# A change to a kernel

A Trainium2 kernel in raw Bass. Each change is traced through the code before it is run; then its result is given, and at the end why.

## The inputs

From the reference program:

~~~python
D_MODEL = 1024
BATCH = 1
SEQ = 256
DEPTH = 2
D_MIX = D_MODEL
DN_HEADS = 4
DN_HEAD_DIM = 128
DN_WIDTH = DN_HEADS * DN_HEAD_DIM
DN_CONV = 4
CHUNK = 64
SC_WIDTH = D_MIX - DN_WIDTH
SC_GROUPS = 4
SC_GROUP_DIM = SC_WIDTH // SC_GROUPS
SC_CONV = 3
D_FF = ((8 * D_MODEL + 3 * 256 - 1) // (3 * 256)) * 256
W_IN_COLS = 4 * DN_WIDTH + 2 * DN_HEADS + 3 * SC_WIDTH
EPS = 1e-6
SSM_WIDTH = 512
SSM_GROUP = 16
SSM_GROUPS = SSM_WIDTH // SSM_GROUP
SSM_STATE = 64
LOG_DT_MIN = math.log(1e-3)
LOG_DT_MAX = math.log(1e-1)
ATTN_HEADS = 8
HEAD_DIM = 64
ATTN_WIDTH = ATTN_HEADS * HEAD_DIM
Q_BLOCK = 128
D_FF_2 = 2816
FFN_RES = 0.5
N_SUB = 3
RMS_EPS = 1e-6
IN_WIDTH = SSM_WIDTH + 3 * ATTN_WIDTH + ATTN_HEADS + 2 * D_MODEL
_drawn_inputs = setup_inputs
def setup_inputs(seed=0):
    out = dict(first_inputs(seed))
    for name, value in second_inputs(seed + 1).items():
        if name != "x":
            out[name + "_2"] = value
    return out
def setup_inputs(seed=0):
    import zlib
    import numpy as np
    out = dict(_drawn_inputs(seed))
    spreads = {}
    factors = {'dn_norm_g': 4.811,
     'sc_norm_g': 3.056,
     'norm2_g': 2.866,
     'final_norm_g': 2.678,
     'mod_b_2': 2.916,
     'norm_pre_2': 4.31,
     'norm_post_2': 5.662,
     'ssm_a_re_2': 64.0,
     'ssm_a_im_2': 25.024,
     'ssm_log_dt_2': 200.0,
     'ssm_b_re_2': 34.872,
     'ssm_b_im_2': 34.504,
     'ssm_c_re_2': 200.0,
     'ssm_c_im_2': 200.0}
    for name, (base, spread) in spreads.items():
        noise = np.random.default_rng([zlib.crc32(name.encode()), seed]).standard_normal(out[name].shape)
        drawn = base * np.exp(spread * noise) if base else spread * noise
        out[name] = __import__('jax').numpy.asarray(drawn.astype(out[name].dtype))
    for name, factor in factors.items():
        out[name] = (out[name] * factor).astype(out[name].dtype)
    return out
~~~

## The kernel

This version passes the check below. Parts that the changes do not touch are left out, as marked.

~~~python
from contextlib import ExitStack
import numpy as np
import concourse.bass as bass
from concourse import mybir
F32 = mybir.dt.float32
F32R = mybir.dt.float32r
ALU = mybir.AluOpType
ACT = mybir.ActivationFunctionType
AX = mybir.AxisListType
P = 128
T = 256
TT = T // P
D = 1024
DT = D // P
LAYERS = 2
EPS = 1e-6
HEADS, HD = 4, 128
TAPS, STAPS = 4, 3
AH, AD = 8, 64
SG, SN, SP_ = 32, 16, 64
ST = SG * SP_ // P
FT = 2816 // P
MODT = 72
BIG = 1e30
ROUND = 12582912.0
# ... lines 26 to 32 stand in the diff
        if 2 * j + 2 < FT:
            out.append(("gu", 2 * j + 2))
        out.append(("down", j))
        if 2 * j + 3 < FT:
            out.append(("gu", 2 * j + 3))
    return out
FIRST = (
# ... lines 40 to 45 left out
    + ffn_order()[:8] + [("grow", 0)] + ffn_order()[8:] + [("acc", 0)]
# ... lines 47 to 56 stand in the diff
    + ffn_order()[:8] + [("grow", 2)] + ffn_order()[8:] + [("post", 2)]
)
def with_mod(steps):
    def room(s):
        if s[2:] == ("down", FT // 2 - 1):
# ... lines 62 to 73 stand in the diff
    return out + [(s[0], s[1], "modsum", 0)]
# ... lines 75 to 79 left out
def numbered():
    n = dict(split=0, pair=0, stat=0, turn=0, bank=0, row=0, h=0, g=0, gt=0, sq=0, x=0, y=0, mod=0)
    out = []
    for B, L, kind, i in STEPS:
# ... lines 84 to 89 left out
        n["bank"] += 3 if kind in ("acc", "post") else 0
# ... lines 91 to 97 stand in the diff
        n["y"] += 4 if kind == "post" else 0
    return out, n
NUMBERED, TOTAL = numbered()
AT = {(B, L, kind, i): n for B, L, kind, i, n in NUMBERED}
def columns(sizes):
    at, out = 0, {}
    for name, n in sizes:
        out[name] = (at, at + n)
        at += n
    return out, at
P1, N1 = columns([("norm1", 8), ("norm2", 8), ("conv", 12 * TAPS), ("sconv", 4 * STAPS), ("dn_g", 1), ("sc_g", 4),
                  ("w_ba", 8 * 8), ("dt_bias", 4), ("a_log", 4), ("mod_b", MODT)])
P2, N2 = columns([("pre", 24), ("post", 24), ("w_f", 8 * 8), ("f_b", 8), ("a_re", ST), ("a_im", ST), ("log_dt", ST),
                  ("d", 4), ("b_re", 4 * P), ("b_im", 4 * P), ("c_re", ST * 32), ("c_im", ST * 32)])
# ... lines 112 to 118 stand in the diff
        def ps(name, shape):
            return ctx.enter_context(nc.psum_tensor(name, shape, F32))
        def sem(name):
            return ctx.enter_context(nc.semaphore(name))
# ... lines 123 to 133 left out
        sq = sb("sq", [P, 2, 2 * T])
# ... lines 135 to 144 left out
        crow = sb("crow", [P, D])
        csil = sb("csil", [P, 2, DT])
        mx = sb("mx", [P, MXN])
        stream = [ps(f"stream{i}", [P, 2, T]) for i in range(2)]
        work = [ps(f"work{i}", [P, 512]) for i in range(4)]
        stat = ps("stat", [P, 512])
        turned = ps("turned", [P, 512])
        def view(tensor, cols, name, lo, hi):
            a, b = cols[name]
            return tensor[:, a + lo:(b if hi is None else a + hi)]
        def c_(name, lo=0, hi=None):
            return view(con, PC, name, lo, hi)
        def p1_(L, name, lo=0, hi=None):
            return view(par1[:, L, :], P1, name, lo, hi)
        def p2_(L, name, lo=0, hi=None):
            return view(par2[:], P2, name, lo, hi)
# ... lines 161 to 169 left out
        ident, triu, ones = c_("ident"), c_("triu"), c_("ones")
# ... lines 171 to 191 left out
        sm = carve(A["small"], [("ba", 16), ("ap", 8), ("tb", 8), ("beta", 8), ("hb", 8), ("ab", 8), ("ln", 8),
# ... lines 193 to 214 stand in the diff
            sem(n) for n in "bank_done ss_done half_done root_done xs_done pe_turn pe_row row_done".split())
        (s_pe_stat, s_sq_done, s_hf_done, s_hhi_done, s_hlo_done, s_gate_th, s_hid_done,
# ... lines 217 to 220 left out
         s_conv_done, s_th_done, s_silu_done, s_qk_sqrt, s_qk_ready, s_pe_kk, s_lt_done, s_qk_done,
# ... lines 222 to 228 stand in the diff
            x_done y_scaled mod_sb c_th csil_done pe_crow crow_done glu_done dve_self act_self pe_ba ba_ap act_ap gates_done
            pe_gc gc_sb dd_done act_eg pe_grow dpre egr_done dec_done decm_done pool_db pe_brow
# ... lines 231 to 242 stand in the diff
                chunks.append(("mod", n["mod"] + 1))
# ... lines 244 to 247 left out
        chunk_of_unit = [c for c, (kind, _) in enumerate(chunks) if kind == "split" for _ in range(2)]
        chunk_of_mod = [c for c, (kind, _) in enumerate(chunks) if kind == "mod"]
        def evacuated(e, *step):
            p = AT[step]["pair"]
            e.wait_ge(banks[p % 2], p // 2 + 1)
# ... lines 253 to 261 left out
        def _(sp):
            sp.dma_start(con[:], const_in).then_inc(con_in, 16)
            sp.dma_start(x[:], x_in).then_inc(x_ld, 16)
            sp.dma_start(par1[:], p1_in).then_inc(p1_ld, 16)
            for c in range(len(chunks)):
                if c >= RAWS:
                    kind, n = chunks[c - RAWS]
                    if kind == "mod":
                        sp.wait_ge(s_mod_used, 2 * n)
                    else:
                        sp.wait_ge(s_lo_ready, n)
# ... lines 273 to 278 stand in the diff
                    sp.dma_start(par2[:], p2_in[:, 1, :]).then_inc(p2_ld, 16)
            for j in range(4):
                sp.wait_ge(s_x_done, TOTAL["x"] - 4 + j + 1)
                sp.dma_start(chunk(out, j), chunk(x, j)).then_inc(stored, 16)
            sp.wait_ge(stored, 16 * 4)
        @block.tensor
        def _(pe):
            mm, tr = nc.tensor.matmul, nc.tensor.transpose
# ... lines 287 to 326 left out
            for B, L, kind, i, n in NUMBERED:
# ... lines 328 to 382 left out
                elif kind == "crow":
                    pe.wait_ge(s_csil_done, 1)
                    for half, dst in enumerate((turned, work[3])):
                        for j in range(4):
                            kt = 4 * half + j
                            last = mm(dst[:, j * P:(j + 1) * P], csil[:, 1, kt:kt + 1].to_broadcast([P, P]), ident,
                                      start=True, stop=True)
# ... lines 390 to 395 stand in the diff
                            kt = 4 * (q % 2) + j
# ... lines 397 to 498 left out
                elif kind in ("scnorm", "headnorm"):
                    for j, dst in enumerate((stat, turned) if kind == "scnorm" else (work[2], work[3])):
                        pe.wait_ge(s_sq_done, n["sq"] + j + 1)
                        mm(dst[:], ones, sq[:, j % 2, :], start=True, stop=True).then_inc(s_pe_stat, 1)
                elif kind == "flog":
                    pe.wait_ge(s_hf_done, n["h"])
                    for c in range(TT):
                        for kt in range(DT):
                            last = mm(turned[:, c * 8:c * 8 + 8], hf[:, kt, c * P:(c + 1) * P],
# ... lines 508 to 515 stand in the diff
                            h = 2 * j + e
                            mm(work[j][:, e * T:(e + 1) * T], s2["lf"][:, h:h + 1].to_broadcast([P, P]), triu_ones,
                               start=True, stop=False, skip_group_check=True)
# ... lines 519 to 545 stand in the diff
# ... lines 546 to 548 left out
                elif kind == "head":
                    hp, e = i // 2, i % 2
                    rows = slice(64 * e, 64 * e + 64)
# ... lines 552 to 570 left out
        def _(act):
            f = nc.scalar.activation
            links = [0]
            def link(ins):
                links[0] += 1
                ins.then_inc(s_act_self, 1)
                act.wait_ge(s_act_self, links[0])
# ... lines 578 to 607 left out
            def round_g(g, slot):
                act.wait_ge(s_hid_done, g + 1)
                f(g_hi[:, slot, :], hid[:, g % 2, :], ACT.Copy).then_inc(s_ghi_done, 1)
# ... lines 611 to 614 left out
            for B, L, kind, i, n in NUMBERED:
# ... lines 616 to 734 left out
                elif kind == "coef" and i == 0:
                    t = s2
                    act.wait_ge(p2_ld, 16 * (L + 1))
                    f(t["dt"], p2_(L, "log_dt"), ACT.Exp).then_inc(s_dt_done, 1)
                elif kind == "coef" and i == 2:
# ... lines 740 to 742 left out
                    f(t["sn"], t["ph"], ACT.Sin, scale=6.2831850).then_inc(s_co_act, 1)
                elif kind == "pair" and B == 2 and i < 8:
                    dst = (u2, q2, k2, v2)[i // 2]
# ... lines 746 to 767 stand in the diff
                    link(f(s2["ab"], s2["ab"], ACT.Exp, scale=-1.0))
                    f(s2["ln"], s2["ab"], ACT.Ln, bias=1.0).then_inc(s_f_act, 1)
                elif kind == "vtok":
                    for c in range(TT):
                        act.wait_ge(s_pe_vt, 2 * L + c + 1)
                        f(vt[:, c, :], work[c][:], ACT.Copy).then_inc(s_vt_sb, 1)
# ... lines 774 to 798 left out
        def _(dve):
            v = nc.vector
            links = [0]
            def link(ins):
                links[0] += 1
                ins.then_inc(s_dve_self, 1)
                dve.wait_ge(s_dve_self, links[0])
# ... lines 806 to 814 left out
            def low_h(n, t, first=0):
                dve.wait_ge(s_hhi_done, n["h"] + t - first + 1)
                v.tensor_tensor(h_lo[:, t, :], hf[:, t, :], h_hi[:, t, :].bitcast(F32), ALU.subtract)\
                    .then_inc(s_hlo_done, 1)
            def inverse_root(n, t):
                dve.wait_ge(s_ss_done, 4 * n["stat"] + 2 * t + 1)
                v.tensor_scalar(half_ms[:, t:t + 1], ss[:, 2 * t:2 * t + 1], 1.0 / D, EPS, ALU.mult, ALU.add)\
# ... lines 822 to 835 stand in the diff
            dve.wait_ge(con_in, 16)
            link(v.scalar_tensor_tensor(csil[:, 0, :], csil[:, 0, :], 1.0, c_("c"), ALU.add, ALU.mult))
            v.tensor_scalar(csil[:, 1, :], csil[:, 0, :], 0.5, None, ALU.mult).then_inc(s_csil_done, 1)
            dve.wait_ge(x_ld, 16)
            dve.wait_ge(p1_ld, 16)
            for B, L, kind, i, n in NUMBERED:
# ... lines 842 to 916 left out
                    link(v.scalar_tensor_tensor(sm["sp"], sm["ap"], 0.0, sm["ln"], ALU.max, ALU.add))
# ... lines 918 to 1068 left out
                        ins = v.scalar_tensor_tensor(s2["B"][:, eight], modv[:, L, sub, 2, :], 1.0 if sub == 1 else 0.5,
                                                     p2_(L, "post")[:, eight], ALU.mult, ALU.mult)
# ... lines 1071 to 1097 left out
                elif kind == "coef" and i == 3:
                    link(TTn(t["t1"], t["em"], t["cs"], ALU.mult))
# ... lines 1100 to 1164 stand in the diff
                elif kind == "flog":
                    dve.wait_ge(s_pe_f, L + 1)
                    v.tensor_tensor(s2["f"].rearrange("p (c n) -> p c n", c=2),
                                    turned[:, 0:16].rearrange("p (c n) -> p c n", c=2),
                                    p2_(L, "f_b").unsqueeze(1).to_broadcast([P, 2, 8]), ALU.add).then_inc(s_f_dve, 1)
                    dve.wait_ge(s_f_act, L + 1)
                    v.scalar_tensor_tensor(s2["lf"], s2["f"], 0.0, s2["ln"], ALU.min, ALU.subtract)\
                        .then_inc(s_lf_done, 1)
                elif kind == "forget":
                    for j in range(AH // 2):
# ... lines 1175 to 1180 stand in the diff
                            v.tensor_tensor(cm[:, 2 * j:2 * j + 2, cols], src[:, :, sc_],
# ... lines 1182 to 1191 left out
                        v.tensor_reduce(s2["mxn"][:, 2 * i + e:2 * i + e + 1], lg[:, i % 2, cols], AX.X, ALU.max,
                                        negate=True).then_inc(s_nm_done, 1)
# ... lines 1194 to 1197 left out
                            v.tensor_scalar(pr[:, k % 2, cols], pr[:, k % 2, cols], s2["rec"][:, 2 * k + e:2 * k + e + 1],
                                            None, ALU.mult).then_inc(s_p_norm, 1)
# ... lines 1200 to 1222 left out
        def _(pool):
            v = nc.gpsimd
            def low_g(g, slot):
                pool.wait_ge(s_ghi_done, g + 1)
                v.tensor_tensor(g_lo[:, slot, :], hid[:, g % 2, :], g_hi[:, slot, :].bitcast(F32), ALU.subtract)\
                    .then_inc(s_glo_done, 1)
            pool.wait_ge(con_in, 16)
            pool.wait_ge(p1_ld, 16)
            for B, L, kind, i, n in NUMBERED:
# ... lines 1232 to 1258 left out
                            .then_inc(s_pool_lts, 1)
# ... lines 1260 to 1287 stand in the diff
    a = {k: np.asarray(v) for k, v in inputs.items()}
# ... lines 1289 to 1292 left out
        both = np.stack([w_[:, c0:c0 + P], w_[:, c1:c1 + P]])
# ... lines 1294 to 1296 left out
    for B, L, kind, i in STEPS:
# ... lines 1298 to 1315 left out
        elif kind in ("out", "mout"):
# ... lines 1317 to 1338 left out
    same = lambda size: (idx[:, None] // size) == (idx[None, :] // size)
    masks = [same(2 * z) & ~same(z) & (idx[:, None] < idx[None, :]) for z in (1, 2, 4, 8, 16, 32, 64)]
    future = np.where(idx[None, :] > idx[:, None], BIG, 0.0)
    const = pack(PC, NC, {
        "ident": np.eye(P), "triu": (idx[:, None] <= idx[None, :]), "ones": np.ones((P, P)),
        "m": np.concatenate(masks, axis=1), "pen": np.concatenate([np.zeros((P, P)), future, future], axis=1),
        "time": np.broadcast_to(np.arange(T)[None, :], (P, T)), "c": tiles(a["c_2"][0]),
        "final": tiles(a["final_norm_g"])})
    w_in = a["w_in"]
    lo = 4 * HEADS * HD
    p1 = np.stack([pack(P1, N1, {
        "norm1": tiles(a["norm1_g"][L]), "norm2": tiles(a["norm2_g"][L]),
        "conv": a["dn_conv_w"][L].reshape(TAPS, 12, P).transpose(2, 1, 0).reshape(P, -1),
        "sconv": a["sc_conv_w"][L].reshape(STAPS, 4, P).transpose(2, 1, 0).reshape(P, -1),
        "dn_g": tiles(a["dn_norm_g"][L]), "sc_g": tiles(a["sc_norm_g"][L]),
        "w_ba": w_in[L][:, lo:lo + 8].reshape(DT, P, 8).transpose(1, 0, 2).reshape(P, -1),
# ... lines 1355 to 1358 left out
        for ut in range(4):
# ... lines 1360 to 1363 left out
    def ssm_c(c):
        out_ = np.zeros((P, ST, 32), f32)
        for st in range(ST):
            for g in range(2):
                out_[64 * g:64 * g + 64, st, 16 * g:16 * g + 16] = c[2 * st + g].T
        return out_.reshape(P, -1)
    p2 = np.stack([pack(P2, N2, {
        "pre": tiles(a["norm_pre_2"][L].reshape(-1)), "post": tiles(a["norm_post_2"][L].reshape(-1)),
        "w_f": a["mix_w_in_2"][L][:, 2048:2056].reshape(DT, P, 8).transpose(1, 0, 2).reshape(P, -1),
        "f_b": rows(a["forget_b_2"][L]), "a_re": tiles(a["ssm_a_re_2"][L].reshape(-1)),
# ... lines 1374 to 1382 stand in the diff
    out = nc.dram_tensor("out", (P, TT, D), F32, kind="ExternalOutput").ap()
# ... lines 1384 to 1386 left out
~~~

## The check

Each version is built for the chip and then run in the instruction-level simulator with its race detector on. The run must end, and the outputs must be finite and agree with the reference within bounds. A version can fail by a data race, a semaphore race, a deadlock, NaN or inf, wrong values, a read of memory that it has not written, or a refusal by the build. The simulator fills memory that was never written with NaN and refuses most reads of bytes that still belong to an earlier tile.

## Change 1, to the kernel above

~~~diff
--- before.py
+++ after.py
@@ -26,7 +26,10 @@
 UNIT = 8 * P
 RAWS = 4
 SLOTS = 4
-COEF = 5
+COEFS = [("coef", 0), ("coef", 1), ("coef", 2), ("coef", 3), ("coef", 4), ("table", 0), ("table", 1), ("coef", 5),
+         ("coef", 6), ("table", 2), ("kzero", 0), ("table", 3), ("bzero", 0), ("table", 4), ("table", 5), ("table", 6),
+         ("table", 7)]
+BLK = T // 2
 def ffn_order():
     out = [("gu", 0), ("gu", 1)]
     for j in range(FT // 2):
@@ -47,10 +50,14 @@
 )
 SECOND = (
     [("mods", 0), ("pre", 0)] + ffn_order()[:8] + [("grow", 0)]
-    + [s for i, step in enumerate(ffn_order()[8:8 + COEF]) for s in (("coef", i), step)] + ffn_order()[8 + COEF:]
+    + [s for i, step in enumerate(ffn_order()[8:8 + len(COEFS)]) for s in (COEFS[i], step)]
+    + ffn_order()[8 + len(COEFS):]
     + [("post", 0), ("pre", 1), ("pair", 0), ("flog", 0), ("pair", 1)]
-    + [s for i in range(12) for s in (("ssm", i), ("pair", 2 + i))]
-    + [("ssm", 12), ("ssm", 13), ("pair", 14), ("ssm", 14), ("ssm", 15), ("pair", 15), ("gelu", 0)]
+    + [("bu", 0), ("pair", 2), ("bu", 1), ("fwd", 0), ("pair", 3), ("rec", 0), ("pair", 4), ("back", 0)]
+    + [s for u in (1, 2, 3) for s in
+       [("pair", 3 * u + 2), ("y", u - 1), ("fwd", u)] + ([("bu", u + 1)] if u < 3 else [])
+       + [("pair", 3 * u + 3), ("rec", u), ("pair", 3 * u + 4), ("back", u)]]
+    + [("pair", 14), ("y", 3), ("gelu", 0), ("pair", 15), ("gelu", 1)]
     + [("forget", 0), ("vtok", 0)] + [s for h in range(AH) for s in (("head", h), ("glu", h))]
     + [("aout", j) for j in range(4)] + [("grow", 1)]
     + [("mout", j) for j in range(DT // 2)] + [("post", 1), ("pre", 2)]
@@ -62,12 +69,23 @@
             return 0
         if s[2] in ("level", "out"):
             return 2 if s[2:] in (("level", 2), ("level", 3), ("level", 4), ("out", 0), ("out", 1)) else 0
+        if s[0] == 2 and first[0]:
+            return {"down": 2}.get(s[2], 0)
         return ({"down": 2} if s[0] == 1 else {"down": 3, "gu": 1, "mout": 1}).get(s[2], 0)
-    n, done, seen, out = sum(room(s) for s in steps), 0, 0, []
-    for s in steps:
+    def rooms():
+        first[0], out = True, []
+        for s in steps:
+            if s[2:] == ("post", 0):
+                first[0] = False
+            out.append(room(s))
+        return out
+    first = [True]
+    sizes = rooms()
+    n, done, seen, out = sum(sizes), 0, 0, []
+    for s, size in zip(steps, sizes):
         out.append(s)
-        if room(s):
-            seen += room(s)
+        if size:
+            seen += size
             while done < (MODT // 2) * seen // n:
                 out.append((s[0], s[1], "mod", done))
                 done += 1
@@ -91,7 +109,7 @@
         n["row"] += kind == "grow"
         n["h"] += {"norm": 8, "pre": 8, "scnorm": 4, "headnorm": 4, "aout": 2}.get(
             kind, 4 if (kind, i) == ("head", AH - 1) else 0)
-        n["g"] += {"gu": 1, "gelu": 4}.get(kind, 0)
+        n["g"] += {"gu": 1, "gelu": 2}.get(kind, 0)
         n["gt"] += kind in ("gu", "glu")
         n["sq"] += {"scnorm": 2, "headnorm": 2, "qknorm": 4}.get(kind, 0)
         n["x"] += 4 if kind in ("acc", "post", "final") else 0
@@ -112,7 +130,7 @@
 PC, NC = columns([("ident", P), ("triu", P), ("ones", P), ("m", 7 * P), ("pen", 3 * P), ("time", T), ("c", 8),
                   ("final", 8)])
 MXN = 17912
-def build(nc, w, x_in, const_in, p1_in, p2_in, out):
+def build(nc, w, x_in, const_in, p1_in, p2_in, bt_in, out):
     with ExitStack() as ctx:
         def sb(name, shape, dt=F32):
             return ctx.enter_context(nc.sbuf_tensor(name, shape, dt))
@@ -193,22 +211,28 @@
                                 ("ea", 4), ("g", 8), ("gc", 16), ("eg", 8), ("ekd", 8), ("d", 8), ("bke", 8),
                                 ("sp", 8)], 160)
         Bx = carve(mx, [("u", 1024), ("q", 1024), ("k", 1024), ("v", 1024), ("sga", 2048), ("sgb", 2048),
-                        ("tab", 1536), ("arg", 512), ("rnd", 512), ("bu", 1024), ("pa", 512), ("pb", 512), ("pc", 512),
-                        ("pd", 512), ("z", 512), ("wv", 1024), ("s", 1024), ("cp", 1024), ("small", 500)], MXN)
+                        ("tab", 2048), ("cp", 2048), ("b0", 1024), ("k0", 512), ("pa", 1024), ("pb", 1024),
+                        ("wv", 1024), ("small", 500)], MXN)
         u2, q2, k2, v2, sga, sgb = (Bx[k].rearrange("p (n t) -> p n t", t=T) for k in
                                     ("u", "q", "k", "v", "sga", "sgb"))
-        tab = Bx["tab"].rearrange("p (b n) -> p b n", b=2)
-        bu, wv, sst = (Bx[k].rearrange("p (b n) -> p b n", b=2) for k in ("bu", "wv", "s"))
-        cp = Bx["cp"].rearrange("p (b s n) -> p b s n", b=2, n=32)
-        a0, b0 = columns([("u", 1024), ("q", 1024), ("k", 1024), ("v", 1024), ("sga", 2048), ("sgb", 2048)])[1], 3072
-        cm = mx[:, a0:a0 + b0].rearrange("p (h n) -> p h n", n=384)
-        G = mx[:, a0:a0 + 3072].rearrange("p (b n) -> p b n", b=3)
+        tabs = [Bx["sgb"][:, 0:1024], Bx["sgb"][:, 1024:2048], Bx["tab"][:, 0:1024], Bx["tab"][:, 1024:2048]]
+        sines, cosines = [t[:, 0:512] for t in tabs], [t[:, 512:1024] for t in tabs]
+        pa, pb, wv, b0 = (Bx[k].rearrange("p (e n) -> p e n", e=2) for k in ("pa", "pb", "wv", "b0"))
+        sst = sq
+        cp = Bx["cp"].rearrange("p (l b s n) -> p l b s n", l=2, b=2, n=32)
+        k0 = Bx["k0"].rearrange("p (u n) -> p u n", u=4)
+        bt = Bx["sga"][:, 0:1024].rearrange("p (e n) -> p e n", e=2)
+        b0t = Bx["sga"][:, 1024:2048].rearrange("p (e n) -> p e n", e=2)
+        a0 = columns([("u", 1024), ("q", 1024), ("k", 1024), ("v", 1024), ("sga", 2048), ("sgb", 2048)])[1]
+        cm = mx[:, a0:a0 + 3072].rearrange("p (h n) -> p h n", n=384)
+        ag = a0 + 5632
+        G = mx[:, ag:ag + 3072].rearrange("p (b n) -> p b n", b=3)
         a1 = a0 + 3584
         lg, pr, pt = (mx[:, a1 + 768 * j:a1 + 768 * (j + 1)].rearrange("p (b n) -> p b n", b=2) for j in range(3))
         vt = Bx["u"].rearrange("p (c n) -> p c n", c=2)
         s2 = carve(Bx["small"], [("A", 24), ("B", 24)] + [(k, 16) for k in
                    ("dt", "re", "im", "ta", "r", "em", "den", "ph", "sh", "sn", "l2", "kr", "ki", "t1", "t2", "f", "ab",
-                    "ln", "lf", "mxn", "sum", "rec", "cs")], 500)
+                    "ln", "lf", "mxn", "sum", "rec", "cs", "lr", "li", "r2", "ph2")], 500)
         (s_mods_done, s_mod_used, s_hi_ready, s_lo_ready, s_unit_done, s_bank0, s_bank1) = (
             sem(n) for n in "mods_done mod_used hi_ready lo_ready unit_done bank0 bank1".split())
         (s_bank_done, s_ss_done, s_half_done, s_root_done, s_xs_done, s_pe_turn, s_pe_row, s_row_done) = (
@@ -222,7 +246,8 @@
          s_pe_tok, s_kd_done, s_vb_done, s_xt_done, s_pool_lts, s_pe_x0, s_x0_sb, s_pe_t, s_t_sb, s_pe_dx,
          s_x_upd, s_z_th, s_c_done, s_pe_u0, s_vn0_done, s_pe_s, s_s_done, s_pe_w, s_w_done, s_pe_u1,
          s_vn1_done, s_qdec_done, s_pe_o, s_os_sqrt, s_ab_done, s_co_dve, s_co_act, s_cre_done, s_tab_arg,
-         s_tab_frac, s_tab_sin, s_pe_bu, s_bu_sb, s_z_in, s_wv_done, s_s_sum, s_pe_y, s_g_in, s_g_tanh,
+         s_k0_zero, s_pe_k0, s_k0_sb, s_b0t_done, s_pe_b0, s_b0_sb,
+         s_tab_sin, s_pe_bu, s_z_sum, s_z_in, s_wv_done, s_s_sum, s_pe_y, s_g_in, s_g_tanh,
          s_pe_f, s_f_dve, s_f_act, s_lf_done, s_pe_ck, s_cm_done, s_pe_vt, s_vt_sb, s_pe_sc, s_lg_done,
          s_nm_done, s_p_exp, s_p_norm, s_pe_pt, s_pt_sb, s_pe_at, s_pads, s_dt_done) = (
             sem(n) for n in """pe_stat sq_done hf_done hhi_done hlo_done gate_th hid_done ghi_done glo_done
@@ -231,12 +256,16 @@
             lt_half conv_done th_done silu_done qk_sqrt qk_ready pe_kk lt_done qk_done pe_tok
             kd_done vb_done xt_done pool_lts pe_x0 x0_sb pe_t t_sb pe_dx x_upd z_th c_done pe_u0
             vn0_done pe_s s_done pe_w w_done pe_u1 vn1_done qdec_done pe_o os_sqrt ab_done co_dve
-            co_act cre_done tab_arg tab_frac tab_sin pe_bu bu_sb z_in wv_done s_sum pe_y g_in g_tanh
+            co_act cre_done tab_arg k0_zero pe_k0 k0_sb b0t_done pe_b0 b0_sb
+            tab_sin pe_bu z_sum z_in wv_done s_sum pe_y g_in g_tanh
             pe_f f_dve f_act lf_done pe_ck cm_done pe_vt vt_sb pe_sc lg_done nm_done p_exp p_norm
             pe_pt pt_sb pe_at pads dt_done""".split())
         banks = [s_bank0, s_bank1]
         loaded = [sem(f"loaded{i}") for i in range(RAWS)]
-        con_in, x_ld, p1_ld, p2_ld, stored = (sem(n) for n in ("con_in", "x_ld", "p1_ld", "p2_ld", "stored"))
+        con_in, x_ld, p1_ld, p2_ld, bt_ld, stored = (sem(n) for n in ("con_in", "x_ld", "p1_ld", "p2_ld", "bt_ld", "stored"))
+        first_of_ffn = [[n for B, L, kind, i, n in NUMBERED if (B, L, kind, i) == (2, layer, "gu", 4)][0]
+                        for layer in range(LAYERS)]
+        turn_of_ffn = [AT[2, layer, "pre", 0]["turn"] for layer in range(LAYERS)]
         chunks = []
         for B, L, kind, i, n in NUMBERED:
             if kind == "mod":
@@ -273,6 +302,10 @@
                 sp.dma_start(raw[:, c % RAWS, :], w[c]).then_inc(loaded[c % RAWS], 16)
                 if c == 6:
                     sp.dma_start(par2[:], p2_in[:, 0, :]).then_inc(p2_ld, 16)
+                for layer in range(LAYERS):
+                    if c == chunk_of_unit[first_of_ffn[layer]["split"]]:
+                        sp.wait_ge(s_xs_done, 4 * turn_of_ffn[layer] + 4)
+                        sp.dma_start(Bx["sga"][:, 0:1024], bt_in[:, layer, :]).then_inc(bt_ld, 16)
                 if c == chunk_of_unit[AT[2, 0, "mout", 0]["split"]]:
                     sp.wait_ge(p2_ld, 16)
                     sp.wait_ge(s_cm_done, 8)
@@ -390,6 +423,8 @@
                         last.then_inc(s_pe_crow, 1)
                 elif kind in ("norm", "pre"):
                     into = turned_into(B, kind, i)
+                    if (B, kind, i) == (2, "pre", 1):
+                        pe.wait_ge(s_b0_sb, 2 * (L + 1))
                     for q in range(2 * TT):
                         pe.wait_ge(s_xs_done, 4 * n["turn"] + q + 1)
                         for j in range(4):
@@ -508,8 +543,7 @@
                                       p2_(L, "w_f", kt * 8, kt * 8 + 8), start=(kt == 0), stop=(kt == DT - 1))
                     last.then_inc(s_pe_f, 1)
                 elif kind == "forget":
-                    pe.wait_ge(s_g_in, 4 * (L + 1))
-                    pe.wait_ge(s_bu_sb, ST * (L + 1))
+                    pe.wait_ge(s_z_in, 16 * (L + 1))
                     pe.wait_ge(s_lf_done, L + 1)
                     for j in range(AH // 2):
                         for e in range(2):
@@ -519,27 +553,55 @@
                             last = mm(work[j][:, e * T + P:(e + 1) * T], s2["lf"][:, 8 + h:9 + h].to_broadcast([P, P]),
                                       triu, start=False, stop=True, skip_group_check=True)
                         last.then_inc(s_pe_ck, 1)
-                elif kind in ("ssm", "gelu"):
-                    if kind == "ssm" and i == 0:
-                        evacuated(pe, 2, L, "pair", 0)
-                        evacuated(pe, 2, L, "pair", 1)
-                        pe.wait_ge(s_cre_done, L + 1)
-                    if kind == "ssm":
-                        if ST * L + i - 1 > 0:
-                            pe.wait_ge(s_bu_sb, ST * L + i - 1)
-                        ut, q = i // 4, i % 4
+                elif kind == "kzero":
+                    pe.wait_ge(s_cre_done, L + 1)
+                    pe.wait_ge(bt_ld, 16 * (L + 1))
+                    pe.wait_ge(s_row_done, 2 * n["row"])
+                    for st in range(ST):
+                        ut, q = st // 4, st % 4
+                        o = stat[32 * q:32 * q + 32, 32 * ut:32 * ut + 32]
+                        mm(o, bt[:, 0, 32 * st:32 * st + 32], cp[:, 0, 0, st, :], start=True, stop=False,
+                           skip_group_check=True)
+                        last = mm(o, bt[:, 1, 32 * st:32 * st + 32], cp[:, 0, 1, st, :], start=False, stop=True,
+                                  skip_group_check=True)
+                    last.then_inc(s_pe_k0, 1)
+                elif kind == "bzero":
+                    pe.wait_ge(s_b0t_done, L + 1)
+                    pe.wait_ge(s_k0_sb, 4 * (L + 1))
+                    for e, dst in enumerate((turned, stat)):
+                        for ut in range(4):
+                            last = tr(dst[:, ut * P:(ut + 1) * P], b0t[:, e, ut * P:(ut + 1) * P], ident)
+                        last.then_inc(s_pe_b0, 1)
+                elif kind == "bu":
+                    evacuated(pe, 2, L, "pair", i // 2)
+                    pe.wait_ge(s_b0_sb, 2 * (L + 1))
+                    if i >= 2:
+                        pe.wait_ge(s_z_in, 16 * L + 4 * (i - 1))
+                    for e, name in enumerate(("b_re", "b_im")):
+                        for q in range(4):
+                            rows = slice(32 * q, 32 * q + 32)
+                            o = work[2 * (i % 2) + e][:, q * BLK:(q + 1) * BLK]
+                            even, odd = (u2[rows, i, :].rearrange("p (k b) -> p b k", b=2)[:, b, :] for b in range(2))
+                            mm(o, b0[rows, e, i * P:(i + 1) * P], even, start=True, stop=False)
+                            last = mm(o, p2_(L, name, i * P, i * P + P)[rows, :], odd, start=False, stop=True)
+                        last.then_inc(s_pe_bu, 1)
+                elif kind == "y":
+                    if i == 2:
+                        pe.wait_ge(s_f_dve, L + 1)
+                    o = (stat, turned)[i // 2][:, (i % 2) * T:(i % 2 + 1) * T].rearrange("p (k b) -> p b k", b=2)
+                    mm(o[:, 0, :], k0[:, i, :], u2[:, i, :].rearrange("p (k b) -> p b k", b=2)[:, 0, :],
+                       start=True, stop=False, skip_group_check=True)
+                    pe.wait_ge(s_s_sum, 8 * L + 2 * (i + 1))
+                    for q in range(4):
                         rows = slice(32 * q, 32 * q + 32)
-                        for e, name in enumerate(("b_re", "b_im")):
-                            last = mm(work[i % 2][:, e * T:(e + 1) * T], p2_(L, name, ut * P, ut * P + P)[rows, :],
-                                      u2[rows, ut, :], start=True, stop=True)
-                        last.then_inc(s_pe_bu, 1)
-                    for k in ([i - 2] if i >= 2 else []) if kind == "ssm" else [ST - 2, ST - 1]:
-                        pe.wait_ge(s_s_sum, 2 * (ST * L + k + 1))
-                        kt, kq = k // 4, k % 4
-                        o = work[2 + kt // 2][32 * kq:32 * kq + 32, (kt % 2) * T:(kt % 2 + 1) * T]
-                        mm(o, cp[:, 0, k, :], sst[:, k % 2, 0:T], start=True, stop=False, skip_group_check=True)
-                        mm(o, cp[:, 1, k, :], sst[:, k % 2, T:2 * T], start=False, stop=True,
-                           skip_group_check=True).then_inc(s_pe_y, 1)
+                        for e in range(2):
+                            mm(o[rows, 1, :], cp[:, 0, e, 4 * i + q, :], sst[:, e, q * BLK:(q + 1) * BLK],
+                               start=e == 0, stop=e == 1, skip_group_check=True)
+                        for e in range(2):
+                            last = mm(o[rows, 0, 1:BLK], cp[:, 1, e, 4 * i + q, :],
+                                      sst[:, e, q * BLK:(q + 1) * BLK - 1], start=False, stop=e == 1,
+                                      skip_group_check=True)
+                    last.then_inc(s_pe_y, 1)
                 elif kind == "vtok":
                     pe.wait_ge(s_cm_done, 8 * (L + 1))
                     for c in range(TT):
@@ -746,22 +808,29 @@
                     f(dst[:, 2 * (i % 2):2 * (i % 2) + 2, :], bank[:], ACT.Copy).then_inc(free, 1)
                 elif kind == "pair" and B == 2:
                     dst, t = (sga, i - 8) if i < 12 else (sgb, i - 12)
+                    if i >= 12:
+                        act.wait_ge(s_s_sum, 8 * L + 2 * ((i - 12) // 2 + 1))
                     f(dst[:, 2 * t:2 * t + 2, :], bank[:], ACT.Tanh, scale=0.5).then_inc(free, 1)
-                elif kind == "ssm":
-                    act.wait_ge(s_tab_frac, ST * L + i + 1)
-                    if 2 * (ST * L + i - 1) > 0:
-                        act.wait_ge(s_s_sum, 2 * (ST * L + i - 1))
-                    f(tab[:, i % 2, 0:512], Bx["arg"], ACT.Sin, scale=6.2831850)
-                    f(tab[:, i % 2, 512:768], Bx["arg"][:, 0:256], ACT.Sin, scale=6.2831850).then_inc(s_tab_sin, 1)
-                    act.wait_ge(s_pe_bu, ST * L + i + 1)
-                    if 2 * (ST * L + i - 1) > 0:
-                        act.wait_ge(s_z_in, 2 * (ST * L + i - 1))
-                    f(bu[:, i % 2, :], work[i % 2][:], ACT.Copy).then_inc(s_bu_sb, 1)
+                elif kind == "table" and i % 2:
+                    act.wait_ge(s_tab_arg, 4 * L + i // 2 + 1)
+                    f(tabs[i // 2], tabs[i // 2], ACT.Sin, scale=6.2831850).then_inc(s_tab_sin, 1)
+                elif kind == "kzero":
+                    act.wait_ge(s_pe_k0, L + 1)
+                    act.wait_ge(s_k0_zero, L + 1)
+                    for q in range(4):
+                        rows = slice(32 * q, 32 * q + 32)
+                        f(k0[rows, :, 32 * q:32 * q + 32], stat[rows, 0:P].rearrange("p (u n) -> p u n", u=4),
+                          ACT.Copy).then_inc(s_k0_sb, 1)
+                elif kind == "bzero":
+                    for e, src in enumerate((turned, stat)):
+                        act.wait_ge(s_pe_b0, 2 * L + e + 1)
+                        f(b0[:, e, :], src[:], ACT.Copy).then_inc(s_b0_sb, 1)
                 elif kind == "gelu":
-                    act.wait_ge(s_g_in, 4 * (L + 1))
-                    f(G[:, 1, :], G[:, 1, :], ACT.Tanh, scale=0.7978845608028654).then_inc(s_g_tanh, 1)
-                    for t in range(4):
-                        round_g(n["g"] + t, t)
+                    half = slice(512 * i, 512 * i + 512)
+                    act.wait_ge(s_g_in, 8 * L + 4 * (i + 1))
+                    f(G[:, 1, half], G[:, 1, half], ACT.Tanh, scale=0.7978845608028654).then_inc(s_g_tanh, 1)
+                    for t in range(2):
+                        round_g(n["g"] + t, 2 * i + t)
                 elif kind == "flog":
                     act.wait_ge(s_f_dve, L + 1)
                     link(f(s2["ab"], s2["f"], ACT.Abs))
@@ -822,14 +891,6 @@
                     .then_inc(s_half_done, 1)
                 dve.wait_ge(s_root_done, TT * n["stat"] + t + 1)
                 link(v.reciprocal(rstd[:, t:t + 1], std[:, t:t + 1]))
-            def turns(i, k):
-                if k > 0:
-                    dve.wait_ge(s_tab_sin, k)
-                for e in range(2):
-                    ins = v.tensor_scalar(Bx["arg"][:, e * T:(e + 1) * T], c_("time"), s2["ph"][:, i:i + 1], 0.25 * e,
-                                          ALU.mult, ALU.add)
-                link(ins)
-                v.tensor_scalar(Bx["rnd"], Bx["arg"], ROUND, ROUND, ALU.add, ALU.subtract).then_inc(s_tab_arg, 1)
             link(v.memset(rawp[:, :, :, 0:3], 0.0))
             v.memset(scp[:, :, 0:2], 0.0).then_inc(s_pads, 1)
             dve.wait_ge(s_c_th, 1)
@@ -1100,65 +1161,119 @@
                     link(TTn(t["t1"], t["t1"], t["em"], ALU.add))
                     link(TTn(t["t1"], t["t1"], t["cs"], ALU.add))
                     link(TTn(t["sn"], t["sn"], t["r"], ALU.mult))
+                    TS(t["lr"], t["t1"], 1.0, None, ALU.add)
+                    v.tensor_copy(t["li"], t["sn"])
+                    TTn(t["r2"], t["r"], t["r"], ALU.mult)
+                    link(TS(t["ph2"], t["ph"], 2.0, None, ALU.mult))
                     link(TTn(t["kr"], t["t1"], t["t2"], ALU.mult))
                     link(TTn(t["ki"], t["sn"], t["den"], ALU.mult))
                     link(TTn(t["kr"], t["kr"], t["ki"], ALU.subtract))
                     link(TTn(t["ki"], t["t1"], t["den"], ALU.mult))
                     link(TTn(t["sn"], t["sn"], t["t2"], ALU.mult))
                     link(TTn(t["ki"], t["ki"], t["sn"], ALU.add))
-                elif kind == "coef" and i == 4:
+                elif kind == "coef":
                     wide = lambda a: a.unsqueeze(2).to_broadcast([P, ST, 32])
-                    cre, cim = (p2_(L, k).rearrange("p (s n) -> p s n", n=32) for k in ("c_re", "c_im"))
-                    tmp = Bx["pa"].rearrange("p (s n) -> p s n", n=32)
-                    link(TTn(cp[:, 0], cre, wide(t["kr"]), ALU.mult))
-                    link(TTn(tmp, cim, wide(t["ki"]), ALU.mult))
-                    link(TTn(cp[:, 0], cp[:, 0], tmp, ALU.subtract))
-                    link(TTn(cp[:, 1], cre, wide(t["ki"]), ALU.mult))
-                    link(TTn(tmp, cim, wide(t["kr"]), ALU.mult))
-                    STT(Bx["cp"][:, 512:1024], Bx["cp"][:, 512:1024], -1.0, Bx["pa"], ALU.mult, ALU.subtract)\
-                        .then_inc(s_cre_done, 1)
-                    dve.wait_ge(s_cre_done, L + 1)
+                    by_state = lambda a: a.rearrange("p (s n) -> p s n", n=32)
+                    t0, t1 = (by_state(pa[:, e, :]) for e in range(2))
+                    if i == 4:
+                        v.memset(Bx["k0"], 0.0).then_inc(s_k0_zero, 1)
+                        cre, cim = (by_state(p2_(L, k)) for k in ("c_re", "c_im"))
+                        TTn(cp[:, 0, 0], cre, wide(t["kr"]), ALU.mult)
+                        link(TTn(t0, cim, wide(t["ki"]), ALU.mult))
+                        TTn(cp[:, 0, 1], cre, wide(t["ki"]), ALU.mult)
+                        link(TTn(t1, cim, wide(t["kr"]), ALU.mult))
+                        TTn(cp[:, 0, 0], cp[:, 0, 0], t0, ALU.subtract)
+                        STT(cp[:, 0, 1], cp[:, 0, 1], -1.0, t1, ALU.mult, ALU.subtract).then_inc(s_cre_done, 1)
+                        dve.wait_ge(s_cre_done, L + 1)
+                    elif i == 5:
+                        TTn(cp[:, 1, 0], cp[:, 0, 0], wide(t["lr"]), ALU.mult)
+                        link(TTn(t0, cp[:, 0, 1], wide(t["li"]), ALU.mult))
+                        TTn(cp[:, 1, 1], cp[:, 0, 1], wide(t["lr"]), ALU.mult)
+                        link(TTn(t1, cp[:, 0, 0], wide(t["li"]), ALU.mult))
+                        TTn(cp[:, 1, 0], cp[:, 1, 0], t0, ALU.add)
+                        link(TTn(cp[:, 1, 1], cp[:, 1, 1], t1, ALU.subtract))
+                    else:
+                        dve.wait_ge(bt_ld, 16 * (L + 1))
+                        bre, bim = (by_state(bt[:, e, :]) for e in range(2))
+                        o0, o1 = (by_state(b0t[:, e, :]) for e in range(2))
+                        TTn(o0, bre, wide(t["lr"]), ALU.mult)
+                        link(TTn(t0, bim, wide(t["li"]), ALU.mult))
+                        TTn(o1, bre, wide(t["li"]), ALU.mult)
+                        link(TTn(t1, bim, wide(t["lr"]), ALU.mult))
+                        link(TTn(o0, o0, t0, ALU.subtract))
+                        TTn(o1, o1, t1, ALU.add).then_inc(s_b0t_done, 1)
+                        dve.wait_ge(s_b0t_done, L + 1)
+                elif kind == "table":
+                    ut = i // 2
+                    if i % 2 == 0:
+                        steps_of = c_("time", 0, BLK).unsqueeze(1).to_broadcast([P, 4, BLK])
+                        turns_of = s2["ph2"][:, 4 * ut:4 * ut + 4].unsqueeze(2).to_broadcast([P, 4, BLK])
+                        link(v.tensor_tensor(sines[ut].rearrange("p (s k) -> p s k", s=4), steps_of, turns_of, ALU.mult))
+                        link(v.tensor_scalar(cosines[ut], sines[ut], 0.25, None, ALU.add))
+                    else:
+                        link(v.tensor_scalar(Bx["wv"], tabs[ut], ROUND, ROUND, ALU.add, ALU.subtract))
+                        v.tensor_tensor(tabs[ut], tabs[ut], Bx["wv"], ALU.subtract).then_inc(s_tab_arg, 1)
+                        dve.wait_ge(s_tab_arg, 4 * L + ut + 1)
                 elif kind == "pair" and B == 2 and i >= 8:
                     evacuated(dve, B, L, kind, i)
                     dst, t = (sga, i - 8) if i < 12 else (sgb, i - 12)
                     two = dst[:, 2 * t:2 * t + 2, :]
                     link(v.tensor_scalar(two, two, 0.5, 0.5, ALU.mult, ALU.add))
-                elif kind == "ssm":
-                    k = ST * L + i
-                    r = s2["r"][:, i:i + 1]
-                    if i == 0:
-                        turns(0, k)
+                elif kind == "fwd":
+                    k = 4 * L + i
+                    br, bi = work[2 * (i % 2)][:], work[2 * (i % 2) + 1][:]
                     dve.wait_ge(s_tab_sin, k + 1)
-                    dve.wait_ge(s_bu_sb, k + 1)
-                    v.tensor_tensor(Bx["pa"], tab[:, i % 2, 256:768], bu[:, i % 2, :], ALU.mult)\
-                        .then_inc(s_z_in, 1)
-                    v.tensor_tensor(Bx["pb"], tab[:, i % 2, 0:512], bu[:, i % 2, :], ALU.mult)\
-                        .then_inc(s_z_in, 1)
-                    if i + 1 < ST:
-                        turns(i + 1, k + 1)
-                    dve.wait_ge(s_z_in, 2 * (k + 1))
-                    v.tensor_tensor(Bx["z"][:, 0:T], Bx["pa"][:, 0:T], Bx["pa"][:, T:2 * T], ALU.add)
-                    link(v.tensor_tensor(Bx["z"][:, T:2 * T], Bx["pb"][:, T:2 * T], Bx["pb"][:, 0:T], ALU.subtract))
-                    if 2 * (k - 1) > 0:
-                        dve.wait_ge(s_s_sum, 2 * (k - 1))
+                    dve.wait_ge(s_pe_bu, 2 * k + 1)
+                    v.tensor_tensor(pa[:, 0, :], cosines[i], br, ALU.mult).then_inc(s_z_in, 1)
+                    v.tensor_tensor(pb[:, 0, :], sines[i], br, ALU.mult).then_inc(s_z_in, 1)
+                    dve.wait_ge(s_pe_bu, 2 * k + 2)
+                    v.tensor_tensor(pa[:, 1, :], sines[i], bi, ALU.mult).then_inc(s_z_in, 1)
+                    v.tensor_tensor(pb[:, 1, :], cosines[i], bi, ALU.mult).then_inc(s_z_in, 1)
+                    dve.wait_ge(s_z_in, 4 * k + 3)
+                    v.tensor_tensor(pa[:, 0, :], pa[:, 0, :], pa[:, 1, :], ALU.add).then_inc(s_z_sum, 1)
+                    dve.wait_ge(s_z_in, 4 * k + 4)
+                    v.tensor_tensor(pb[:, 0, :], pb[:, 1, :], pb[:, 0, :], ALU.subtract).then_inc(s_z_sum, 1)
+                elif kind == "rec":
+                    k = 4 * L + i
+                    for e, z in enumerate((pa[:, 0, :], pb[:, 0, :])):
+                        dve.wait_ge(s_z_sum, 2 * k + e + 1)
+                        for q in range(4):
+                            r = s2["r2"][:, 4 * i + q:4 * i + q + 1]
+                            v.tensor_tensor_scan(wv[:, e, q * BLK:(q + 1) * BLK], r.to_broadcast([P, BLK]),
+                                                 z[:, q * BLK:(q + 1) * BLK], 0.0, ALU.mult, ALU.add)\
+                                .then_inc(s_wv_done, 1)
+                elif kind == "back":
+                    k = 4 * L + i
+                    dve.wait_ge(s_wv_done, 8 * k + 4)
+                    v.tensor_tensor(pa[:, 0, :], cosines[i], wv[:, 0, :], ALU.mult).then_inc(s_ab_done, 1)
+                    dve.wait_ge(s_wv_done, 8 * k + 8)
+                    v.tensor_tensor(pb[:, 0, :], sines[i], wv[:, 0, :], ALU.mult).then_inc(s_ab_done, 1)
+                    v.tensor_tensor(pa[:, 1, :], sines[i], wv[:, 1, :], ALU.mult).then_inc(s_ab_done, 1)
+                    v.tensor_tensor(pb[:, 1, :], cosines[i], wv[:, 1, :], ALU.mult).then_inc(s_ab_done, 1)
+                    if k > 0:
+                        dve.wait_ge(s_pe_y, k)
+                    dve.wait_ge(s_ab_done, 4 * k + 3)
+                    v.tensor_tensor(sst[:, 0, :], pa[:, 0, :], pa[:, 1, :], ALU.subtract).then_inc(s_s_sum, 1)
+                    dve.wait_ge(s_ab_done, 4 * k + 4)
+                    v.tensor_tensor(sst[:, 1, :], pb[:, 0, :], pb[:, 1, :], ALU.add).then_inc(s_s_sum, 1)
+                    dve.wait_ge(s_s_sum, 2 * k + 2)
+                elif kind == "gelu":
+                    half = slice(512 * i, 512 * i + 512)
+                    dve.wait_ge(s_pe_y, 4 * L + 2 * (i + 1))
                     for e in range(2):
-                        v.tensor_tensor_scan(wv[:, i % 2, e * T:(e + 1) * T], r.to_broadcast([P, T]),
-                                             Bx["z"][:, e * T:(e + 1) * T], 0.0, ALU.mult, ALU.add)\
-                            .then_inc(s_wv_done, 1)
-                elif kind == "gelu":
-                    dve.wait_ge(s_pe_y, ST * (L + 1))
-                    dve.wait_ge(s_s_sum, 2 * ST * (L + 1))
-                    for t in range(4):
-                        link(v.scalar_tensor_tensor(G[:, 0, t * T:(t + 1) * T], u2[:, t, :], p2_(L, "d", t, t + 1),
-                                                    work[2 + t // 2][:, (t % 2) * T:(t % 2 + 1) * T], ALU.mult, ALU.add))
-                    v.tensor_scalar(G[:, 2, :], G[:, 0, :], 0.5, None, ALU.mult).then_inc(s_g_in, 1)
-                    link(v.tensor_tensor(G[:, 1, :], G[:, 0, :], G[:, 0, :], ALU.mult))
-                    v.tensor_scalar(G[:, 1, :], G[:, 1, :], 0.044715, 1.0, ALU.mult, ALU.add).then_inc(s_g_in, 1)
-                    dve.wait_ge(s_g_in, 4 * L + 2)
-                    v.tensor_tensor(G[:, 1, :], G[:, 1, :], G[:, 0, :], ALU.mult).then_inc(s_g_in, 2)
-                    dve.wait_ge(s_g_tanh, L + 1)
-                    for t in range(4):
-                        g = n["g"] + t
+                        t = 2 * i + e
+                        ins = v.scalar_tensor_tensor(G[:, 0, t * T:(t + 1) * T], u2[:, t, :], p2_(L, "d", t, t + 1),
+                                                     (stat, turned)[i][:, e * T:(e + 1) * T], ALU.mult, ALU.add)
+                        ins.then_inc(s_g_in, 1)
+                    dve.wait_ge(s_g_in, 8 * L + 4 * i + 2)
+                    v.tensor_scalar(G[:, 2, half], G[:, 0, half], 0.5, None, ALU.mult)
+                    link(v.tensor_tensor(G[:, 1, half], G[:, 0, half], G[:, 0, half], ALU.mult))
+                    v.tensor_scalar(G[:, 1, half], G[:, 1, half], 0.044715, 1.0, ALU.mult, ALU.add).then_inc(s_g_in, 1)
+                    dve.wait_ge(s_g_in, 8 * L + 4 * i + 3)
+                    v.tensor_tensor(G[:, 1, half], G[:, 1, half], G[:, 0, half], ALU.mult).then_inc(s_g_in, 1)
+                    dve.wait_ge(s_g_tanh, 2 * L + i + 1)
+                    for e in range(2):
+                        t, g = 2 * i + e, n["g"] + e
                         dve.wait_ge(s_glo_done, g - 1)
                         v.scalar_tensor_tensor(hid[:, g % 2, :], G[:, 1, t * T:(t + 1) * T], 1.0,
                                                G[:, 2, t * T:(t + 1) * T], ALU.add, ALU.mult).then_inc(s_hid_done, 1)
@@ -1175,6 +1290,7 @@
                         dve.wait_ge(s_pe_ck, 4 * L + j + 1)
                         if j == 0:
                             dve.wait_ge(s_hid_done, n["g"])
+                            dve.wait_ge(s_pe_y, 4 * (L + 1))
                         src = work[j][:].rearrange("p (h n) -> p h n", h=2)
                         for cols, sc_ in ((slice(0, T), slice(0, T)), (slice(T, T + P), slice(0, P))):
                             w_ = cols.stop - cols.start
@@ -1260,28 +1376,8 @@
                 elif kind == "gu":
                     low_g(n["g"], i % 4)
                 elif kind == "gelu":
-                    for t in range(4):
-                        low_g(n["g"] + t, t)
-                elif kind == "ssm":
-                    k = ST * L + i
-                    if i == 0:
-                        pool.wait_ge(s_tab_arg, k + 1)
-                        v.tensor_tensor(Bx["arg"], Bx["arg"], Bx["rnd"], ALU.subtract).then_inc(s_tab_frac, 1)
-                    if i + 1 < ST:
-                        pool.wait_ge(s_tab_arg, k + 2)
-                        v.tensor_tensor(Bx["arg"], Bx["arg"], Bx["rnd"], ALU.subtract).then_inc(s_tab_frac, 1)
-                    pool.wait_ge(s_wv_done, 2 * (k + 1))
-                    if 2 * k > 0:
-                        pool.wait_ge(s_s_sum, 2 * k)
-                    v.tensor_tensor(Bx["pc"], tab[:, i % 2, 256:768], wv[:, i % 2, :], ALU.mult).then_inc(s_ab_done, 1)
-                    v.tensor_tensor(Bx["pd"], tab[:, i % 2, 0:512], wv[:, i % 2, :], ALU.mult).then_inc(s_ab_done, 1)
-                    pool.wait_ge(s_ab_done, 2 * (k + 1))
-                    if k - 1 > 0:
-                        pool.wait_ge(s_pe_y, k - 1)
-                    v.tensor_tensor(sst[:, i % 2, 0:T], Bx["pc"][:, 0:T], Bx["pc"][:, T:2 * T], ALU.subtract)\
-                        .then_inc(s_s_sum, 1)
-                    v.tensor_tensor(sst[:, i % 2, T:2 * T], Bx["pd"][:, 0:T], Bx["pd"][:, T:2 * T], ALU.add)\
-                        .then_inc(s_s_sum, 1)
+                    for t in range(2):
+                        low_g(n["g"] + t, 2 * i + t)
 def kernel(**inputs):
     import concourse.bacc as bacc
     from concourse.bass_utils import run_bass_kernel_spmd
@@ -1374,9 +1470,12 @@
         "a_im": tiles(a["ssm_a_im_2"][L].reshape(-1)), "log_dt": tiles(np.repeat(a["ssm_log_dt_2"][L], SP_)),
         "d": tiles(a["ssm_d_2"][L]), "b_re": ssm_b(a["ssm_b_re_2"][L]), "b_im": ssm_b(a["ssm_b_im_2"][L]),
         "c_re": ssm_c(a["ssm_c_re_2"][L]), "c_im": ssm_c(a["ssm_c_im_2"][L])}) for L in range(LAYERS)], axis=1)
+    bt = np.stack([np.concatenate([ssm_c(a["ssm_b_re_2"][L].transpose(0, 2, 1)),
+                                   ssm_c(a["ssm_b_im_2"][L].transpose(0, 2, 1))], axis=1)
+                   for L in range(LAYERS)], axis=1)
     def token_major(m):
         return m.reshape(TT, P, D).transpose(1, 0, 2)
-    ins = {"w": w, "x_in": token_major(a["x"][0]), "const_in": const, "p1_in": p1, "p2_in": p2}
+    ins = {"w": w, "x_in": token_major(a["x"][0]), "const_in": const, "p1_in": p1, "p2_in": p2, "bt_in": bt}
     ins = {k: np.ascontiguousarray(v) for k, v in ins.items()}
     nc = bacc.Bacc("TRN2", target_bir_lowering=False, num_devices=1)
     aps = [nc.dram_tensor(k, v.shape, F32, kind="ExternalInput").ap() for k, v in ins.items()]
~~~

### Trace

1. Hunks in order.
- `COEFS` (17 steps) replaces `COEF`; `BLK` = 128.
- SECOND: `kzero`, `bzero`, `table` inside the first FFN; `bu/fwd/rec/back/y` replace `ssm`; two `gelu` steps.
- `with_mod`: `rooms()`, fewer mods in the first FFN of B=2.
- `numbered`: `gelu` counts 2.
- `build` gains `bt_in`.
- `Bx` is recarved; `sst = sq`; `G` moves; `bt`, `b0t` lie in sga, two tables in sgb.
- Semaphores: k0, b0, z_sum added; tab_frac, bu_sb removed.
- SP: bt DMA into sga.
- PE: `pre` wait, `forget` wait, `kzero`, `bzero`, `bu`, `y` on stat, turned, work.
- ACT: `table`, `kzero`, `bzero`, `gelu`, sgb gating.
- DVE: coef 3 to 6, `table`, `fwd`, `rec`, `back`, `gelu`, one `forget` wait.
- Pool: ssm removed, `gelu` halved.
- Host: `bt` packed.

2. Space. The carve ends: sgb 8192, tab 10240, cp 12288, b0 13312, k0 13824, pa 14848, pb 15872, wv 16896, small 17396, below 17912. `small` holds 48 + 27*16 = 480 of 500. `G` starts at 8192+5632 = 13824 and spans pa, pb and wv exactly. The sizes fit.

3. Steps. FT = 22 gives 22 gu and 11 down, 33 entries; 8+17 = 25, so every COEFS entry is paired. In `with_mod`, `first` is a list bound before `rooms()` runs, and the `while` ends at 36 since seen reaches n. No gap here.

4. bt DMA. SP, after issuing the raw chunk holding gu 4, waits `s_xs_done` at `4 * turn + 4` of pre 0. Can this stop the stream? Pre 0 stands before gu 0, so it needs only chunks already issued. Can bt land on live sga? Layer 0's gates are consumed before post 1, and pre 0 of layer 1 follows post 2. Readers are DVE coef 6 and PE kzero, each with `bt_ld` at 16*(L+1). Later ACT writes sga in pair 8 after ACT's own waits on `s_pe_k0` and `s_pe_b0`; `s_pe_b0` follows `s_b0t_done`, which follows DVE's reads of bt. Closed.

5. Tables. DVE fills 512 sines and 512 cosines, rounds into wv, increments `s_tab_arg` to 4L+ut+1; ACT takes Sin in place; fwd waits `s_tab_sin` k+1. Tables 0 and 1 lie in sgb. Pairs 12 and 13 overwrite table 0 after `s_s_sum` 8L+2; pairs 14 and 15 overwrite table 1 after 8L+4. Those values follow back 0 and back 1, which wait on the products that read the tables. All those backs precede pair 12 in step order, so no cycle arises.

6. fwd/rec/back, k=0. Products bring `s_z_in` to 4; sums wait 3 and 4; scans wait `s_z_sum` 1 and 2; back waits `s_wv_done` 4 before overwriting pa[:,0] and 8 before pb[:,0]; sums wait `s_ab_done` 3 and 4; the step ends on `s_s_sum` 2. At k=3 the values are 16, 8, 32, 16, 8. The next fwd or gelu writes pa only after that last wait. sst is rewritten after `s_pe_y` k: for k=1 that is y 0, which precedes fwd 1. Races are not seen here.

7. bu. Banks work[0],[1] for even i, work[2],[3] for odd. i=2 waits `s_z_in` 16L+4, i=3 waits 16L+8: the fwd reads of the same banks. Each q opens with start=True on b0 and closes with start=False before the next q, so its accumulation is intact. u2 comes through `evacuated` pair i//2; b0 through `s_b0_sb`.

8. kzero and bzero. Each 32x32 block runs start=True then start=False back to back, so a later start clears only finished groups. k0's off-diagonal zeros are awaited by ACT through `s_k0_zero`. bzero reuses stat after `s_k0_sb` 4(L+1), and pre 1 waits `s_b0_sb` before reusing turned or stat. y 2 reuses turned after `s_f_dve`.

9. y, i=0, bank stat. With columns split as (k b), `o[:, 0, :]` is the 128 even columns of 0..255 and `o[:, 1, :]` the odd ones. First issue: `mm(o[:, 0, :], k0[:, i, :], ... start=True, stop=False`. The even group is left open over four quadrants. Then for q=0 comes `mm(o[rows, 1, :], cp[:, 0, e, ...], start=e == 0`, which for e=0 is start=True on partitions 0..31 of the same bank. Does that touch the even columns?
The Trainium skill's PSUM page states that a first-matmul flag clears the written bits of the whole 2 KiB bank on each quadrant written, whichever columns it addresses, leaving data in place, and that a second such flag makes an open group's next matmul overwrite its partial sum.
So after this instruction quadrant 0's even columns have data k0*u and clear bits.

10. Follow-on. For e=1 the odd columns add properly. Then `mm(o[rows, 0, 1:BLK], cp[:, 1, e, ...], start=False`, e=0, meets clear bits on even columns 2,4,..,254: it overwrites k0*u and sets the bits. e=1 adds. Result: tokens 2..254 (even) hold only C·λ·s(k-1); the direct C·B·u(2k) term is gone. Token 0 alone keeps it. For q=1, 2, 3 the clear falls on their own quadrants with the same sequence, so all 128 rows lose the term; i=1, 2, 3 repeat it in stat and turned. `skip_group_check=True` is on every matmul of the group, so the group check does not object.

11. Is the loss small? The recurrence needs y(2k) = C·λ·s(k-1) + (C·B)·u(2k); the second term is the newest input's full contribution. `ssm_c` is scaled by 200 and `ssm_b` by about 34.7, so the SSM path is not hidden beside `d`. It passes gelu and glu into the block output of half the tokens in both layers. Everything written stays finite.

12. gelu and forget. gelu 0 waits `s_pe_y` 4L+2 and reads stat; gelu 1 waits 4L+4 and reads turned. `s_g_in` goes 8L+2, +3, +4 per half, matching ACT. forget's cm overwrites tab and cp after `s_pe_y` 4(L+1). These hold.

13. Weighing. No race, deadlock or unwritten read was found in the printed lines; omitted uses of `sq`, stat and turned cannot be checked. The lost k0 term is certain on every schedule, since it follows from TensorE program order, and should appear as finite values outside the bounds.

Verdict before the run: it gives wrong values (chance of passing: 8 in 100).

### Result

The version failed with a data race.

~~~text
PsumBankConflict: PSUM bank conflict (core 0): PE WRITE(work0) and the earlier PE WRITE(work0) both use PSUM bank 2, partitions 0-31, and nothing orders them: the earlier instruction is PE instruction #6270 and engine PE is only synchronized with PE instructions through #6204. PSUM collision: two Tensor Engine matmuls from different row tiles (stationary operands at SBUF partitions 0 and 32, tiling mode 32x128) write the same PSUM bank quadrant (partitions 0-127 and 0-127) without ordering. The PE array runs different row tiles of one tiling mode concurrently; on trn2 this is NRT error 1004 (PSUM_COLLISION) at 4 or more fp32 columns per matmul and silently wrong sums at 1-2 columns.
Prior Instruction I-7714 :  PE Matmult out=[dt.float32@work0_set:[[512, 128], [1, 128]]] in=[dt.float32@mx_set+1:[[17912, 32], [2, 128]], dt.float32@par2_set+172:[[2220, 32], [1, 128]]] start_tensor_calc=False stop_tensor_calc=True tile_size=(32, 128) tile_position=(0, 0) 
Current Instruction I-7715 :  PE Matmult out=[dt.float32@work0_set+128:[[512, 128], [1, 128]]] in=[dt.float32@mx_set+573184:[[17912, 32], [2, 128]], dt.float32@mx_set+585472:[[17912, 32], [1, 128]]] start_tensor_calc=True stop_tensor_calc=False tile_size=(32, 128) tile_position=(32, 0) 
~~~

## Trying a fix

Both instructions in the message belong to `bu` 0, e=0. The prior one is the odd-token matmul of q=0, which writes `work0` columns 0 to 127 from partitions 0-31. The current one is the even-token matmul of q=1, which writes columns 128 to 255 from partitions 32-63. Change 1 put four row tiles into one bank, and queue order alone does not order row tiles. PE is synchronized only through #6204. The repair has to make each row tile wait for the previous one's completion. Doing that through `s_pe_bu` keeps the bank layout and the whole-bank reads of `fwd`, and needs no new semaphore. A second fault, found in steps 9 and 10 of the trace, is in `y`: the odd columns' `start=True` clears the bits of the open even group. Issuing all the odd groups first cures it.

~~~diff
--- before.py
+++ after.py
@@ -578,6 +578,8 @@
                     if i >= 2:
                         pe.wait_ge(s_z_in, 16 * L + 4 * (i - 1))
-                    for e, name in enumerate(("b_re", "b_im")):
-                        for q in range(4):
+                    for q in range(4):
+                        if q > 0:
+                            pe.wait_ge(s_pe_bu, 4 * (4 * L + i) + q)
+                        for e, name in enumerate(("b_re", "b_im")):
                             rows = slice(32 * q, 32 * q + 32)
                             o = work[2 * (i % 2) + e][:, q * BLK:(q + 1) * BLK]
@@ -590,6 +592,4 @@
                         pe.wait_ge(s_f_dve, L + 1)
                     o = (stat, turned)[i // 2][:, (i % 2) * T:(i % 2 + 1) * T].rearrange("p (k b) -> p b k", b=2)
-                    mm(o[:, 0, :], k0[:, i, :], u2[:, i, :].rearrange("p (k b) -> p b k", b=2)[:, 0, :],
-                       start=True, stop=False, skip_group_check=True)
                     pe.wait_ge(s_s_sum, 8 * L + 2 * (i + 1))
                     for q in range(4):
@@ -598,4 +598,8 @@
                             mm(o[rows, 1, :], cp[:, 0, e, 4 * i + q, :], sst[:, e, q * BLK:(q + 1) * BLK],
                                start=e == 0, stop=e == 1, skip_group_check=True)
+                    mm(o[:, 0, :], k0[:, i, :], u2[:, i, :].rearrange("p (k b) -> p b k", b=2)[:, 0, :],
+                       start=True, stop=False, skip_group_check=True)
+                    for q in range(4):
+                        rows = slice(32 * q, 32 * q + 32)
                         for e in range(2):
                             last = mm(o[rows, 0, 1:BLK], cp[:, 1, e, 4 * i + q, :],
@@ -1224,8 +1228,7 @@
                     br, bi = work[2 * (i % 2)][:], work[2 * (i % 2) + 1][:]
                     dve.wait_ge(s_tab_sin, k + 1)
-                    dve.wait_ge(s_pe_bu, 2 * k + 1)
+                    dve.wait_ge(s_pe_bu, 4 * k + 4)
                     v.tensor_tensor(pa[:, 0, :], cosines[i], br, ALU.mult).then_inc(s_z_in, 1)
                     v.tensor_tensor(pb[:, 0, :], sines[i], br, ALU.mult).then_inc(s_z_in, 1)
-                    dve.wait_ge(s_pe_bu, 2 * k + 2)
                     v.tensor_tensor(pa[:, 1, :], sines[i], bi, ALU.mult).then_inc(s_z_in, 1)
                     v.tensor_tensor(pb[:, 1, :], cosines[i], bi, ALU.mult).then_inc(s_z_in, 1)
~~~

Each `bu` now raises `s_pe_bu` four times, and q waits for 4k+q, so no two row tiles share a bank unordered. `fwd` waits for 4k+4, the last increment of its own unit. In `y` the odd groups are finished before the k0 matmul clears the bits, and the even sums then add to k0*u. The waits point backward in PE order, so they add no cycle. The main risk is a fault hidden behind the first, at reused `sq`, `stat` or `turned`. Chance of passing: 70 in 100.

The patched version passed the check.

The run confirms that ordered row tiles and the new `s_pe_bu` counts pass; it was not repeated on a chip. The patch cures the collision and keeps change 1's layout and steps. Waiting was not the only possible repair, as the try's "has to" says: a separate bank for each row tile would also meet the rule. It gives up overlap between row tiles, `fwd`'s start on the e=0 half, and issuing the k0 matmul before the `s_s_sum` wait. No run tested the `y` hunk alone, so the pass does not prove it.

## Why change 1 failed

The rule is in the message and on the Trainium skill's PSUM page: different row tiles must not write one bank at the same time, and software must order them. Disjoint columns and queue order do not help.

The removed `ssm` code was protected: one q per step, alternating `work[i % 2]`, with `s_bu_sb` before a bank returned.

A chip is harmed: the page measured error 1004 from 4 fp32 columns, and these matmuls have 128.

The trace in hindsight. Step 7 went wrong. It checked banks, waits and groups, and settled on "so its accumulation is intact", assuming that consecutive TensorE writes into one bank need no ordering. It never looked at the stationary partitions: `b0[rows, e, i * P:(i + 1) * P]` over four q, beside an `o` whose bank does not depend on q, was enough to see the fault. Step 13's "No race" inherited that. Its appeal to program order is sound for the `y` matmuls, whose stationary operands all span 128 partitions, but the same trust fails for `bu`, whose row tiles differ.

Steps 9 and 10 apply the page's zero-region rule correctly to `y`, but the failing run reported the collision instead, and the patched version mended both places at once, so no run shown confirms the forecast of values outside the bounds. Step 11 assumed the term is large from factors 200 and about 34.7. It ignored `'ssm_log_dt_2': 200.0` before `ACT.Exp`: if the drawn values span `LOG_DT_MIN` to `LOG_DT_MAX`, dt underflows to zero and takes the whole SSM term with it. That is likely, not run, because the draw is left out. By the page, the old order in `y` would lose the term on a chip for even tokens 2 to 254, wherever it is not zero.

To carry over. When matmuls on fewer than 128 stationary partitions belong to different row tiles of one tiling mode, as the K=32 ones of `bu` do, check that those row tiles write different PSUM banks or quadrants, or that a wait on completion or an explicit drain separates them; disjoint columns and issue order do not suffice.
